# A change to a kernel

A Trainium2 kernel in raw Bass. Each change is traced through the code before it is run; then its result is given, and at the end why.

## The inputs

From the reference program:

~~~python
D_MODEL = 1024
BATCH = 1
SEQ = 512
DEPTH = 2
DEC_BATCH = 8
DEC_SEQ = 4
PAST_LEN = 2048
PAGE_SIZE = 128
N_EVEN = (DEPTH + 1) // 2
N_ODD = DEPTH // 2
D_SCONV = D_MODEL // 2
SCONV_W = 3
RET_HEADS = 4
RET_DK = (D_MODEL // 2) // RET_HEADS
RET_DV = RET_DK
RET_CHUNK = 128
ROPE_BASE = 10000.0
NSA_HEADS = 16
NSA_KV = 4
NSA_GROUP = NSA_HEADS // NSA_KV
NSA_DH = D_MODEL // NSA_HEADS
CMP_LEN = 32
CMP_STRIDE = 16
CMP_HIDDEN = 2 * NSA_DH
SLC_BLOCK = 64
SLC_TOPN = 16
WINDOW = 512
Q_BLOCK = 128
D_FF = 256 * ((8 * D_MODEL // 3 + 255) // 256)
FFN_W = 3
ALPHA = (2.0 * DEPTH) ** 0.25
BETA = (8.0 * DEPTH) ** -0.25
LN_EPS = 1e-5
NEG_INF = -1e30
FORCE_BONUS = 1e4
EVEN_SPLITS = [D_SCONV, D_SCONV, D_SCONV, RET_HEADS * RET_DK, RET_HEADS * RET_DK, RET_HEADS * RET_DV, RET_HEADS * RET_DV]
D_IN_EVEN = sum(EVEN_SPLITS)
D_MIX_EVEN = D_SCONV + RET_HEADS * RET_DV
ODD_SPLITS = [NSA_HEADS * NSA_DH] + [NSA_KV * NSA_DH] * 6 + [3 * NSA_HEADS]
~~~

The reference program's inputs, by name, type and shape:

~~~text
x_prompt: float32 [1, 512, 1024]
x_sample: float32 [8, 4, 1024]
state_sconv: float32 [1, 8, 2, 512]
state_ret: float32 [1, 8, 4, 128, 128]
cache_cmp_k: float32 [1, 160, 128, 4, 64]
cache_cmp_v: float32 [1, 160, 128, 4, 64]
cache_slc_k: float32 [1, 160, 128, 4, 64]
cache_slc_v: float32 [1, 160, 128, 4, 64]
cache_win_k: float32 [1, 8, 512, 4, 64]
cache_win_v: float32 [1, 8, 512, 4, 64]
state_ffn_conv: float32 [2, 8, 2, 2816]
page_table: int32 [8, 16]
w_in_even: float32 [1, 1024, 3584]
sconv_w: float32 [1, 3, 512]
sconv_b: float32 [1, 512]
ret_gn_g: float32 [1, 512]
w_out_even: float32 [1, 1024, 1024]
w_in_odd: float32 [1, 1024, 2608]
cmp_pe: float32 [1, 2, 32, 64]
cmp_w1: float32 [1, 2, 2048, 128]
cmp_w2: float32 [1, 2, 128, 64]
w_out_odd: float32 [1, 1024, 1024]
ln_mix_g: float32 [2, 1024]
ln_mix_b: float32 [2, 1024]
ffn_w_up: float32 [2, 1024, 5632]
ffn_conv_w: float32 [2, 3, 2816]
ffn_conv_b: float32 [2, 2816]
ffn_w_down: float32 [2, 2816, 1024]
ln_ffn_g: float32 [2, 1024]
ln_ffn_b: float32 [2, 1024]
~~~

## The kernel

This version passes the check below. Parts that the changes do not touch are left out, as marked.

~~~python
from contextlib import ExitStack
import numpy as np
import concourse.bass as bass
from concourse import mybir
F32 = mybir.dt.float32
F32R = mybir.dt.float32r
I32 = mybir.dt.int32
ALU = mybir.AluOpType
ACT = mybir.ActivationFunctionType
AX = mybir.AxisListType
MAP = 53080
D = 1024
SEQ, NB, NT = 512, 8, 4
NS = NB * NT
T = SEQ + NS
HT = T // 2
KC = D // 128
# ... lines 18 to 20 left out
PAST, PAGE = 2048, 128
NPG = PAST // PAGE
# ... lines 23 to 30 left out
ALPHA = 4.0 ** 0.25
# ... lines 32 to 45 left out
        self.sem, self.n = sem, len(names)
        self.index = {name: k for k, name in enumerate(names)}
    def at(self, name, r=0):
        return r * self.n + (self.index[name] + 1)
def layout_consts():
# ... lines 51 to 88 left out
    pair, b2, tt = t // 8, t // 4 % 2, t % 4
# ... lines 90 to 103 left out
KEEP = ["ident", "mean_d", "causal", "cmp_mask", "cmp_valid", "head_of_row", "token_of_row", "heads_sum",
# ... lines 105 to 107 left out
def build(nc, A):
    ctx = ExitStack()
    with ctx:
        def sem(name):
            return ctx.enter_context(nc.semaphore(name))
        ptab = ctx.enter_context(nc.sbuf_tensor("ptab", [1, NB * NPG], I32))
        ps = ctx.enter_context(nc.psum_tensor("ps", [128, 8, 512], F32))
        map_at = (nc.sbuf_base + 31) // 32 * 32
        WG = KC * 48
        BIG_AT = 2 * KC * T
        RING_AT = BIG_AT + 28 * T
        SLOTS_AT = RING_AT + 8 * 1024
        GATES_AT = SLOTS_AT + 4 * 4096
        REST_AT = GATES_AT + 2 * WG
        def place(name, start, end, dtype):
            return start, end, nc.alloc_sbuf_tensor_at(name, [128, end - start], dtype, offset=map_at + 4 * start)
        F = [place("big", BIG_AT, RING_AT, F32), place("ring", RING_AT, SLOTS_AT, F32), place("slots", SLOTS_AT, GATES_AT, F32),
             place("gates_w", GATES_AT, GATES_AT + WG, F32), place("rest", REST_AT, MAP, F32)]
# ... lines 126 to 131 stand in the diff
            return t[:, at - start:at - start + n]
        def alloc(n, base=None):
            b = top if base is None else base
            b[0] += n
            return span(F, b[0] - n, n)
        def as_f32(v):
            return v.bitcast(F32)
        def by_chunk(v, k):
            return v.rearrange("p (k t) -> p k t", k=k)
        xhs, xls = (by_chunk(span(R, k * KC * T, KC * T), KC) for k in range(2))
        big, bigs = (by_chunk(span(v, BIG_AT, 28 * T), 28) for v in (F, R))
        split = span(R, RING_AT, 4 * 1024).rearrange("p (s h n) -> p s h n", s=2, h=2)
        raw_at = RING_AT + 4 * 1024
        raw = [span(F, raw_at + (3 - s) * 1024, 1024) for s in range(4)]
        slots = span(F, SLOTS_AT, 4 * 4096).rearrange("p (s n) -> p s n", s=4)
        wg = span(F, GATES_AT, WG)
        wg_l, wg_h = (by_chunk(span(R, GATES_AT + k * WG, WG), KC) for k in range(2))
        y_at = GATES_AT - KC * T
        y = by_chunk(span(F, y_at, KC * T), KC)
# ... lines 151 to 156 stand in the diff
        K = {}
        at = 0
        for k in KEEP:
# ... lines 160 to 165 stand in the diff
        for k, n in VECS:
            K[k] = vec_all[:, at:at + n]
            at += n
# ... lines 169 to 171 left out
        e = [SLOTS_AT]
# ... lines 173 to 175 left out
        at = 0
# ... lines 177 to 182 left out
        rope_t = alloc(T, e)
# ... lines 184 to 215 left out
        ln_first, ln_shift_sum, ln_shift, ln_z01, ln_w = (
            sem(n) for n in ("ln_first", "ln_shift_sum", "ln_shift", "ln_z01", "ln_w"))
# ... lines 218 to 223 left out
        def half(v):
            return v.rearrange("p (h t) -> p h t", h=2)
# ... lines 226 to 228 left out
        def feed(eng, part, name, take, gap=None):
# ... lines 230 to 253 left out
        def pset(s):
            return ps[:, 2 * s:2 * s + 2, 0:HT]
        rope_pe = sem("rope_pe")
        RD = Steps(sem("rope_dve"), ["sin", "cos", "add"])
# ... lines 258 to 333 left out
        slot_in = [sem(f"slot_in{s}") for s in range(4)]
        kv_store = sem("kv_store")
        NP = Steps(sem("prep_pe"), ["gate", "gT", "grow", "V0", "V1", "V2", "V3", "F", "k1", "v1", "k2", "v2"])
        NA = Steps(sem("prep_act"), ["sig", "V0", "V2", "C", "Bk", "hk", "Bv", "hv"])
        ND = Steps(sem("prep_dve"), ["C", "X", "gtok", "gm", "grow", "V1", "V3", "F", "ca0", "cb0", "prek", "ca1", "cb1", "prev", "kcc", "vcc"])
# ... lines 339 to 350 left out
        half_of = [slice(0, 64), slice(64, 128)]
        q_in, out_free = sem("q_in"), sem("out_free")
        XP = Steps(sem("smp_pe"), ["ck0", "ck1", "k20", "k21", "sc", "cv0", "J", "v20", "ss0", "ss1", "ws", "cv1",
                                   "tc", "ts0", "ts1", "tw", "ts2", "ts3", "v21", "pv0", "pv1", "po"])
        XD = Steps(sem("smp_dve"), ["pre0", "pre1", "kc0", "kc1", "cmx", "crc", "cp", "pre2", "pj", "im", "sc1", "sc2",
                                    "eq", "tri", "r1", "gt", "r2", "rk", "mk", "cf", "pg", "vc0", "sv", "sf", "smx",
# ... lines 357 to 359 left out
        XQ = sem("qb_ready")
        win_in = sem("win_in")
# ... lines 362 to 367 stand in the diff
                                                               skip_runtime_bounds_check_because="a page table holds pages")
            for g, v in enumerate(pages):
                eng.dma_start(slots[:, slot, (first + g) * 256:(first + g + 1) * 256],
                              A[cache][bass.ds(v, 1), :, :].rearrange("a p n -> (a p) n")).then_inc(landed or slot_in[slot], 16)
        def key_pages(sp, r, last):
            def after(name):
                sp.wait_ge(XP.sem, XP.at(name, r))
                sp.sem_inc(turn, 1)
# ... lines 376 to 378 left out
            if not last:
                after("ss0")
                load_pages(sp, "cmp_k", 0, r, 0, ahead=1)
            after("cv1")
            load_pages(sp, "slc_v", 3, r, 1, 0, NPG // 2, landed=half_in)
            if not last:
                load_pages(sp, "cmp_k", 1, r, 1, ahead=1)
        def feed_in1(eng, part, take):
# ... lines 387 to 406 left out
        def NSA_PE(pe, product):
# ... lines 408 to 493 left out
            def o(R, u, i, gp):
# ... lines 495 to 505 left out
                if br:
                    blocks = slice(32 * i, 32 * i + 32)
# ... lines 508 to 511 left out
            def two_rounds(i, last):
                for gp in range(2):
                    end = last and gp == 1
                    R = i * 2 + gp
                    for u in U:
                        if u < 6:
                            s(R, u + 2, gp)
                        elif not end:
                            s(R, u + 2, 1 - gp)
                        t(R, u)
# ... lines 522 to 527 stand in the diff
            s(0, 1, 0)
            for h in range(2):
                pe.wait_ge(CD.sem, CD.at(f"mul{h}"))
                for q2 in range(2):
                    for g2 in range(2):
                        for gp in range(2):
                            tile = q2 * 4 + g2 * 2 + gp
                            mm = pe.transpose(ps[:, 4 + 2 * h + tile // 4, tile % 4 * 128:tile % 4 * 128 + 128],
                                              prob_c[:, h, g2, q2, 4 * gp:4 * gp + 4, :].rearrange("p x n -> p (x n)"), K["ident"])
                mm.then_inc(cmp_t, 1)
            pe.wait_ge(cmp_copy, 2)
            for i in range(4):
# ... lines 540 to 559 stand in the diff
                    pe.wait_ge(XA.sem, XA.at(f"h{b}", r))
                    hg = hid_s[b].rearrange("p (g h n) -> p g h n", g=2, h=2)
                    for g2 in range(2):
                        mm = pe.matmul(ps[64 * g2:64 * g2 + 64, 4, b * 256:b * 256 + 254].rearrange("p (g n) -> p g n", g=2),
# ... lines 564 to 577 stand in the diff
                    pe.wait_ge(XA.sem, XA.at(f"h{2 + b}", r))
                    for g in range(4):
                        mm = pe.matmul(ps[0:NCMP, 5, b * 256 + g * 64:b * 256 + g * 64 + 64], hid_s[b][:, g * 128:g * 128 + NCMP],
                                       w2[:, 1, :], start=True, stop=True)
                    mm.then_inc(XP.sem, 1)
                for b in range(2):
                    pe.wait_ge(slot_in[b], 256 * (2 + 2 * r))
                pages = [slots[:, b, :].rearrange("p (pg g n) -> p pg g n", pg=NPG, g=2) for b in range(2)]
                for t in (2, 3, 0, 1):
# ... lines 587 to 589 left out
                    for g in range(2):
                        for b in range(2):
                            pe.matmul(ps[64 * b:64 * b + 64, t, :].rearrange("p (pg n) -> p pg n", pg=4), qb[:, b, g, :],
# ... lines 593 to 612 left out
                pe.wait_ge(XD.sem, XD.at("pg", r))
                pe.transpose(ps[0:NCMP, 6, 256:384], pc[:, 0:NCMP], K["ident"]).then_inc(XP.sem, 1)
                pe.wait_ge(XD.sem, XD.at("sP", r))
                for q in range(4):
                    if q == 2:
# ... lines 618 to 620 left out
                        pe.transpose(ps[0:32, 4, 128:256], sc_w[:, 512:544], K["ident"]).then_inc(XP.sem, 1)
# ... lines 622 to 645 left out
                pe.wait_ge(slot_in[2], 256 * (2 + 2 * r))
                pe.wait_ge(slot_in[3], 384 * r + 384)
# ... lines 648 to 662 left out
            product("out1", lambda k: (bigs[:, ATT_H + k, :], bigs[:, ATT_L + k, :]), lambda k: pe.wait_ge(att_lo, 1 + k // 4), shift=2)
        def NSA_ACT(act, take, hi):
# ... lines 665 to 667 left out
            for t in (0, 2):
                act.wait_ge(NP.sem, NP.at(f"V{t}"))
                act.activation(v_nat_p[:, :, t, :], ps[:, t, :].rearrange("p (v n) -> p v n", v=2), ACT.Copy).then_inc(NA.sem, 1)
# ... lines 671 to 683 left out
            def q_copy(row, gp):
                act.activation(q_st[gp].unsqueeze(1), big[:, bass.ds(row, 1), 0:SEQ], ACT.Copy).then_inc(q_in, 1)
# ... lines 686 to 695 left out
            def ta(R, u):
# ... lines 697 to 699 left out
                act.activation(pt_b[u % 2][:, 0:8, :].rearrange("p (k t) n -> p k (t n)", k=2)[:, :, 0:n], ps[:, 5:7, 0:n],
                               ACT.Copy).then_inc(UN.sem["ta"], 1)
            def round_(i, gp, last):
                R = i * 2 + gp
                if gp == 0:
                    q_copy(i + 4, 1)
                elif not last:
                    q_copy(i + 1, 0)
                for u in U:
# ... lines 709 to 714 stand in the diff
            act.wait_ge(ND.sem, ND.at("vcc"))
            q_copy(0, 0)
            act.sem_inc(out_free, 1)
            act.sem_inc(UN.sem["ta"], LEAD["ta"])
# ... lines 719 to 722 left out
            for h in range(2):
                act.wait_ge(cmp_t, h + 1)
                act.activation(pt_cmp[:, 8 * h:8 * h + 8, :].rearrange("p (k t) n -> p k (t n)", k=2),
                               ps[:, 4 + 2 * h:6 + 2 * h, :], ACT.Copy).then_inc(cmp_copy, 1)
            e(0, 0)
            with act.Fori(0, 3) as i:
                round_(i, 0, False)
# ... lines 730 to 754 stand in the diff
                act.wait_ge(XP.sem, XP.at("tw", r))
                act.activation(pt4(4), ps[:, 5, :], ACT.Copy)
                act.activation(pt_fw[0:32, :], ps[0:32, 4, 128:256], ACT.Copy).then_inc(XA.sem, 1)
                act.wait_ge(XP.sem, XP.at("ts2", r))
                act.activation(pt4(2), ps[:, 2, :], ACT.Copy).then_inc(XA.sem, 1)
                act.wait_ge(XP.sem, XP.at("ts3", r))
                act.activation(pt4(3), ps[:, 3, :], ACT.Copy)
                act.activation(pt_fs[0:32, :], ps[0:32, 6, 384:512], ACT.Copy).then_inc(XA.sem, 1)
            with act.Fori(0, 4) as r:
                pair(r)
# ... lines 765 to 767 left out
            for u in range(2):
                act.activation(bigs[:, ATT_H + 4 * u:ATT_H + 4 * u + 4, :], big[:, 4 * u:4 * u + 4, :], ACT.Copy).then_inc(att_hi, 1)
            hi(PB["out1"] + 1, 1, PB["out1"] // 4 + 1)
        def NSA_DVE(ve, take, lo):
# ... lines 772 to 794 left out
            ve.tensor_reduce(growv, grow_m, AX.X, ALU.add).then_inc(ND.sem, 1)
# ... lines 796 to 798 left out
            ve.wait_ge(NP.sem, NP.at("F"))
            ve.tensor_copy(fresh_v[0:32, :, :], ps[0:32, 4, :].rearrange("p (v n) -> p v n", v=2)).then_inc(ND.sem, 1)
            ve.wait_ge(cmp_zero, 2)
            for v in range(2):
# ... lines 803 to 806 left out
                ve.tensor_tensor(cb, cb, ps[:, b0 + 1, 129:130], ALU.add).then_inc(ND.sem, 1)
# ... lines 808 to 810 left out
                ve.tensor_tensor(hid_p[:, :, 0:31], ps[:, (6, 0)[v], 0:128].rearrange("p (g n) -> p g n", g=4)[:, :, 0:31],
                                 bs_p[:, :, 1:32], ALU.add).then_inc(ND.sem, 1)
# ... lines 813 to 817 left out
            for h in range(2):
# ... lines 819 to 825 left out
                ve.tensor_tensor(rows_c[:, h, :, :], rows_c[:, h, :, :], nmax_c[:, h, :].unsqueeze(2).to_broadcast([128, 32, 32]),
                                 ALU.add).then_inc(CD.sem, 1)
# ... lines 828 to 836 left out
            def a(R, u):
# ... lines 838 to 841 left out
                ve.tensor_tensor(d, d, K["causal"].unsqueeze(1).to_broadcast([128, 2, 128]), ALU.add).then_inc(UN.sem["dm"], 1)
                UN.done(ve, "dm", R, u)
                ve.tensor_reduce(nmax[:, br, :], ps[:, 2 * br:2 * br + 2, 0:n], AX.X, ALU.max, negate=True).then_inc(UN.sem["mx"], 1)
            def b(i, gp, u):
                R = i * 2 + gp
# ... lines 847 to 851 left out
                ve.tensor_tensor(fac[:, br, :].unsqueeze(1), fac[:, br, :].unsqueeze(1),
                                 gtok[:, qt, bass.ds(i + 4 * gp, 1), 2 * br:2 * br + 2], ALU.mult).then_inc(UN.sem["fa"], 1)
# ... lines 854 to 858 left out
            def round_(i, gp, last):
                R = i * 2 + gp
                for u in U:
# ... lines 862 to 875 stand in the diff
                    if c >= 2:
                        ve.wait_ge(XP.sem, XP.at(f"k2{b}", r))
                    ve.tensor_tensor(hid_s[b].rearrange("p (g n) -> p g n", g=4)[:, :, 0:NCMP],
                                     ps[:, 2 * b, :].rearrange("p (g n) -> p g n", g=4)[:, :, 0:NCMP],
                                     bs_s[b].rearrange("p (g n) -> p g n", g=4)[:, :, 1:NC], ALU.add).then_inc(XD.sem, 1)
# ... lines 881 to 896 stand in the diff
                step("im", ve.tensor_reduce(score, pj[:, 0:132].rearrange("p (m n) -> p m n", n=4), AX.X, ALU.add))
                step("sc1", ve.tensor_tensor(score, score, pj[:, 4:136].rearrange("p (m n) -> p m n", n=4)[:, :, 0], ALU.add))
                step("sc2", ve.tensor_tensor(score, score, K["bonus"], ALU.add))
# ... lines 900 to 903 left out
                step("r1", ve.tensor_reduce(rank_a, cmpx, AX.X, ALU.add))
                step("gt", ve.tensor_tensor(cmpx, other, own, ALU.is_gt))
                step("r2", ve.tensor_reduce(rank_b, cmpx, AX.X, ALU.add))
                step("rk", ve.tensor_tensor(rank_a, rank_a, rank_b, ALU.add))
                step("mk", ve.tensor_scalar(rank_a, rank_a, TOPN - 0.5, NEG, ALU.is_gt, ALU.mult))
                step("cf", ve.tensor_copy(s_fac[:, 0:1].unsqueeze(1), growv[:, 0:1, bass.ds(r, 1)]))
                ve.tensor_scalar(pc[:, 0:NCMP], pc[:, 0:NCMP], s_fac[:, 0:1], None, ALU.mult).then_inc(XD.sem, 1)
# ... lines 911 to 916 stand in the diff
                                 ps[:, 0:4, :].rearrange("p k (m n) -> p (k m) n", n=64),
                                 rank_a[:, 0:32].unsqueeze(2).to_broadcast([128, 32, 64]), ALU.add).then_inc(XD.sem, 1)
# ... lines 919 to 924 stand in the diff
                step("wf", ve.tensor_tensor(sc_w[:, 512:544].unsqueeze(1), ps[:, 7, 256:288].unsqueeze(1), fm, ALU.add))
                ve.tensor_reduce(s_nm[:, 2:3], sc_w, AX.X, ALU.max, negate=True).then_inc(XD.sem, 1)
                for k, (name, buf) in enumerate((("s", sc_s), ("w", sc_w))):
                    f = s_fac[:, 1 + k:2 + k]
                    ve.wait_ge(XA.sem, XA.at(name + "e", r))
# ... lines 930 to 940 stand in the diff
                src = ps[:, 7, 256:512].rearrange("p (G b g h j t) -> p G b g h j t", G=2, b=2, g=2, h=2, j=4)
                for g in range(2):
                    for h in range(2):
# ... lines 944 to 951 stand in the diff
                ve.tensor_tensor(bigs[:, ATT_L + 4 * u:ATT_L + 4 * u + 4, :], big[:, 4 * u:4 * u + 4, :],
                                 as_f32(bigs[:, ATT_H + 4 * u:ATT_H + 4 * u + 4, :]), ALU.subtract).then_inc(att_lo, 1)
            lo(PB["out1"] + 1, 1, None)
        def NSA_POOL(po, stores, hist_store):
            po.wait_ge(ln_x, 16)
            po.dma_start(w1, A["w1"]).then_inc(w1_in, 16)
# ... lines 958 to 964 left out
            po.wait_ge(ND.sem, ND.at("F"))
# ... lines 966 to 973 left out
            po.sem_inc(smp_zero, 1)
            def pair(r):
                prev = not (isinstance(r, int) and r == 0)
                if prev:
                    po.wait_ge(XP.sem, XP.at("pv1", r - 1))
                    po.wait_ge(win_out, 128 * r)
                for g in range(2):
                    for h in range(2):
                        src = big[64 * h:64 * h + 64, 4 * g:4 * g + 4, bass.ds(SEQ + r * 8, 8)].rearrange("p j (b t) -> p b j t", b=2)
                        c0 = g * 32 + h * 16
                        op = po.tensor_copy(qb[64 * h:64 * h + 64, :, g, c0:c0 + 16].rearrange("p b (j t) -> p b j t", j=4), src)
                op.then_inc(XQ, 1)
                for b in range(2):
                    load_pages(po, "cmp_v", 2 + b, r, b)
                for b in range(2):
                    po.dma_start(win_k[:, b, :, :], A["win_k"][bass.ds(r * 2 + b, 1), :, :, :].rearrange("a p g n -> (a p) g n")).then_inc(win_in, 16)
                    for q in range(2):
                        po.dma_start(big[:, 12 + 2 * b + q, 0:512].rearrange("p (t n) -> p t n", t=2),
                                     A["win_v"][bass.ds(r * 2 + b, 1), 2 * q:2 * q + 2, :, :].rearrange("a t p n -> p (a t) n")).then_inc(win_in, 16)
                def selected(b):
                    po.wait_ge(XP.sem, XP.at(f"cv{b}", r))
                    po.sem_inc(turn_v, 1)
                    load_pages(po, "slc_v", 2 + b, r, b, (0, NPG // 2)[b], (NPG, NPG // 2)[b])
                selected(0)
                po.wait_ge(win_in, 96 * (r + 1))
                po.sem_inc(turn_v, 1)
                for b in range(2):
                    po.dma_start(A["o_win_k"][bass.ds(r * 2 + b, 1), :, :, 0:W - NT].rearrange("a p g n -> (a p) g n"),
                                 win_k[:, b, :, NT:W]).then_inc(win_out, 16)
                    ov = A["o_win_v"][bass.ds(r * 2 + b, 1), :, :]
                    wv = big[:, 12 + 2 * b:14 + 2 * b, 0:512]
                    po.dma_start(ov[:, 0:124, :].rearrange("a p n -> (a p) n"), wv[NT:128, 0, 0:256]).then_inc(win_out, 16)
                    po.dma_start(ov[:, 124:252, :].rearrange("a p n -> (a p) n"), wv[:, 0, 256:512]).then_inc(win_out, 16)
                    po.dma_start(ov[:, 252:508, :].rearrange("a (t p) n -> p (a t) n", t=2),
                                 wv[:, 1, :].rearrange("p (t n) -> p t n", t=2)).then_inc(win_out, 16)
                selected(1)
# ... lines 1010 to 1017 left out
        def _(sp):
# ... lines 1019 to 1022 left out
            def stream(name, first=False):
                w = A["w_" + name]
                count = dict((g[0], g[1]) for g in GEMMS)[name]
                if name.startswith("down"):
                    with sp.Fori(0, 2) as i:
                        for q in range(12):
                            m, part = q // 3, q % 3
# ... lines 1030 to 1059 left out
            sp.wait_ge(out_done, 16 * (KC // 2))
        @block.tensor
        def _(pe):
# ... lines 1063 to 1073 left out
            def product(name, rhs, ready=None, gap=None, shift=None):
                count = dict((g[0], g[1]) for g in GEMMS)[name]
                if name.startswith("down"):
                    layer = int(name[-1])
                    for i in range(2):
                        for q in range(12):
                            m, part = q // 3, q % 3
# ... lines 1081 to 1181 left out
            def sample_outputs_gap():
# ... lines 1183 to 1185 left out
                for h in range(RH):
# ... lines 1187 to 1189 left out
                    for b in range(NB):
                        cs = slice(h * 32 + b * NT, h * 32 + b * NT + NT)
# ... lines 1192 to 1205 left out
                        pe.wait_ge(RD.sem, RD.at("add", 7))
# ... lines 1207 to 1255 left out
        def _(act):
# ... lines 1257 to 1331 left out
            def norm(r, name):
                pp = 3 if name.startswith("down") else 1
                shift, delta = ln_row(r, 3), ln_row(r, 0)
# ... lines 1335 to 1405 left out
        def _(ve):
            def lo(n, s, turn, size=1024):
                ve.wait_ge(w_hi, n + 1)
                ve.tensor_tensor(split[:, s % 2, 1, 0:size], raw[s][:, 0:size], as_f32(split[:, s % 2, 0, 0:size]),
                                 ALU.subtract).then_inc(w_lo, 1)
            def take_odd(name, i, s, scale=None):
                ve.wait_ge(pieces, PB[name] + i * 4 + (s + 1))
                dst = big[:, bass.ds(i * 4 + s, 1), :].rearrange("p a (h t) -> p (a h) t", h=2)
                if scale is None:
                    ve.tensor_copy(dst, pset(1)).then_inc(freed[1], 1)
                else:
                    ve.tensor_scalar(dst, pset(1), scale, None, ALU.mult).then_inc(freed[1], 1)
            lo(0, 0, 1)
            for k in range(KC):
                ve.wait_ge(x0_hi, k + 1)
                ve.tensor_tensor(xls[:, k, :], big[:, 20 + k, :], as_f32(xhs[:, k, :]), ALU.subtract).then_inc(x0_lo, 1)
# ... lines 1422 to 1426 left out
            def rope_gap(n):
                ve.wait_ge(rope_pe, n + 1)
                if n:
                    ve.wait_ge(RD.sem, RD.at("add", n - 1))
# ... lines 1431 to 1434 left out
                ve.tensor_tensor(big[:, n, :], big[:, n, :], rope_t, ALU.add).then_inc(RD.sem, 1)
# ... lines 1436 to 1464 left out
            def retention_gap(g):
# ... lines 1466 to 1472 left out
                elif g < 12:
                    if g == 4:
                        ve.wait_ge(RD.sem, RD.at("add", 7))
# ... lines 1476 to 1488 left out
            def new_states(h):
                for u in range(2):
# ... lines 1491 to 1493 left out
                    ve.scalar_tensor_tensor(out=st, in0=st, scalar=float(gam4[h]),
                                            in1=ps[:, (2 * h + u) % 2, :].rearrange("p (b e) -> p b e", b=4),
                                            op0=ALU.mult, op1=ALU.add).then_inc(st_s, 1)
# ... lines 1497 to 1499 left out
            ve.tensor_tensor(bigs[:, MIX_L[0]:MIX_L[3] + 1, :], big[:, HZ:HZ + 4, :], as_f32(bigs[:, MIX_H:MIX_H + 4, :]),
                             ALU.subtract).then_inc(mix_lo, 1)
            ve.wait_ge(wg_hi, 1)
            ve.tensor_tensor(wg_l.rearrange("p k n -> p (k n)"), wg, as_f32(wg_h.rearrange("p k n -> p (k n)")), ALU.subtract).then_inc(wg_lo, 1)
            def head_lo(h):
                ve.wait_ge(mix_hi, 2 + h)
                ve.tensor_tensor(bigs[:, MIX_L[4 + h], :], big[:, QZ + h, :], as_f32(bigs[:, MIX_H + 4 + h, :]),
                                 ALU.subtract).then_inc(mix_lo, 1)
            def gn_center(h):
                o = big[:, QZ + h, :]
                ve.wait_ge(GN["mean"], h + 1)
                ve.tensor_tensor(half(o), half(o), ps[:, 4:6, 0:HT], ALU.subtract).then_inc(GN["cen"], 1)
# ... lines 1512 to 1534 left out
            head_lo(RH - 1)
            def norm(r, name):
                pp = 3 if name.startswith("down") else 1
                shift = ln_row(r, 3)
                def first_rows(m):
                    ve.wait_ge(pieces, PB[name] + (m + 1) * pp)
# ... lines 1541 to 1549 stand in the diff
                    ve.scalar_tensor_tensor(out=y[:, m, :], in0=as_f32(xhs[:, m, :]), scalar=float(ALPHA), in1=y[:, m, :],
                                            op0=ALU.mult, op1=ALU.add).then_inc(ln_w, 1)
                for n in range(8 * pp):
# ... lines 1553 to 1559 left out
                    else:
                        ve.wait_ge(pieces, PB[name] + (m + 1) * pp)
                        ve.wait_ge(ln_w, 12 * r + 2 * (m - 2) + 2)
                        ve.tensor_tensor(half(y[:, m, :]), half(y[:, m, :]), pset(m % 2), ALU.add).then_inc(freed[m % 2], 1)
                    if m == 1:
                        ve.wait_ge(ln_shift, r + 1)
                        ve.wait_ge(ln_first, 2 * r + 2)
                        for k in range(2):
                            ve.tensor_tensor(y[:, k, :], y[:, k, :], shift, ALU.subtract).then_inc(ln_z01, 1)
# ... lines 1569 to 1572 left out
                ve.tensor_tensor(half(ln_row(r, 1)), ps[:, 6:8, 0:HT], half(shift), ALU.subtract).then_inc(ln_v, 1)
# ... lines 1574 to 1576 left out
                for m in range(KC + 1):
                    if m < KC:
                        if m < CEN_POOL:
                            ve.wait_ge(ln_cen_pool, CEN_POOL * r + m + 1)
                        else:
                            ve.wait_ge(ln_cen, (KC - CEN_POOL) * r + m - CEN_POOL + 1)
                        ve.scalar_tensor_tensor(out=y[:, m, :], in0=y[:, m, :], scalar=K["ln_g"][:, 8 * r + m:8 * r + m + 1],
                                                in1=ln_row(r, 1), op0=ALU.mult, op1=ALU.mult).then_inc(ln_nrm, 1)
                    if m and r < 3:
                        ve.wait_ge(ln_hi, 8 * r + m)
                        ve.scalar_tensor_tensor(out=xls[:, m - 1, :], in0=y[:, m - 1, :], scalar=K["ln_b"][:, 8 * r + m - 1:8 * r + m],
                                                in1=as_f32(xhs[:, m - 1, :]), op0=ALU.add, op1=ALU.subtract).then_inc(ln_x, 1)
                    if CEN_POOL <= m + 2 < KC:
                        ve.wait_ge(ln_delta, r + 1)
                        ve.tensor_tensor(y[:, m + 2, :], y[:, m + 2, :], ln_row(r, 0), ALU.subtract).then_inc(ln_cen, 1)
                if r < 3:
                    lo(*next_piece(name, 8 * pp - 1))
            def ffn(layer):
# ... lines 1595 to 1597 left out
                def row(jb, u, peeled):
# ... lines 1599 to 1606 left out
                    ve.tensor_scalar(c, a[:, 0:CO], w[:, 0:1], w[:, 3:4], ALU.mult, ALU.add).then_inc(fd.sem, 1)
                    for q in (1, 2):
                        ve.wait_ge(fd.sem, fd.at(f"c{q - 1}", j + base))
                        ve.scalar_tensor_tensor(out=c, in0=a[:, q:q + CO], scalar=w[:, q:q + 1], in1=c,
                                                op0=ALU.mult, op1=ALU.add).then_inc(fd.sem, 1)
# ... lines 1612 to 1615 left out
                    ve.tensor_tensor(half(h), half(ffn_g[:, u, :]), pset(1), ALU.mult).then_inc(freed[1], 1)
                    ve.wait_ge(hid_hi, j + base + 1)
                    ve.tensor_tensor(hid_l[:, bass.ds(j, 1), :], h.unsqueeze(1), as_f32(bigs[:, bass.ds(j, 1), :]),
                                     ALU.subtract).then_inc(hid_lo, 1)
# ... lines 1620 to 1634 left out
        def _(po):
# ... lines 1636 to 1642 left out
            for c in range(4):
# ... lines 1644 to 1653 left out
                po.tensor_scalar(conv_c[:, 0:CO], conv_u[:, 0:CO], sw[:, c, 0:1], sw[:, c, 3:4], ALU.mult, ALU.add).then_inc(ya.sem, 1)
                for q in (1, 2):
                    po.tensor_scalar(conv_d, conv_u[:, q:q + CO], sw[:, c, q:q + 1], None, ALU.mult).then_inc(ya.sem, 1)
                    po.wait_ge(ya.sem, ya.at(f"t{q}", c))
                    po.tensor_tensor(conv_c[:, 0:CO], conv_c[:, 0:CO], conv_d, ALU.add).then_inc(ya.sem, 1)
# ... lines 1659 to 1740 left out
def kernel(**inputs):
# ... lines 1742 to 1796 left out
    R = run_bass_kernel_spmd(nc, [arrays], core_ids=[0]).results[0]
    R = {n: np.asarray(R["out_" + n]) for n in OUTS}
    yT = R["o_x"].transpose(2, 1, 0).reshape(T, D)
    def conv_states(v, n):
        rows = v.transpose(2, 1, 0).reshape(18, n)
# ... lines 1802 to 1815 left out
~~~

## The check

Each version is built for the chip and then run in the instruction-level simulator with its race detector on. The run must end, and the outputs must be finite and agree with the reference within bounds. A version can fail by a data race, a semaphore race, a deadlock, NaN or inf, wrong values, a read of memory that it has not written, or a refusal by the build. The simulator fills memory that was never written with NaN and refuses most reads of bytes that still belong to an earlier tile.

## Change 1, to the kernel above

~~~diff
--- before.py
+++ after.py
@@ -126,6 +126,10 @@
         R = [place("x_parts", 0, BIG_AT, F32R), place("big_parts", BIG_AT, RING_AT, F32R),
              place("piece_parts", RING_AT, RING_AT + 4 * 1024, F32R), place("hidden_parts", SLOTS_AT, SLOTS_AT + FC * T, F32R),
              place("gates_w_low", GATES_AT, GATES_AT + WG, F32R), place("gates_w_high", GATES_AT + WG, REST_AT, F32R)]
+        chunk_at = [RING_AT + 7 * 1024, RING_AT + 7 * 1024 + 512, GATES_AT, REST_AT + 2 * 64 + 2 * 128]
+        chunk_hi = [place(f"chunk_hi{k}", at, at + 512, F32R)[2] for k, at in enumerate(chunk_at)]
+        slots_low = place("slots_low", SLOTS_AT, GATES_AT, F32R)[2]
+        x_sum = place("x_sum", 0, KC * T, F32)[2]
         top = [REST_AT]
         def span(regions, at, n):
             start, _, t = next(v for v in regions if v[0] <= at and at + n <= v[1])
@@ -151,6 +155,10 @@
         hid_l = by_chunk(span(R, SLOTS_AT, FC * T), FC)
         assert SLOTS_AT + FC * T <= y_at
         w1 = span(F, BIG_AT + 20 * T, 4096).rearrange("p (v n) -> p v n", v=2)
+        w1_h, w1_l = (span(R, at, 4096).rearrange("p (v n) -> p v n", v=2) for at in (KC * T, BIG_AT + 20 * T))
+        w1_pieces, w1_h_pieces, w1_l_pieces = (v.rearrange("p v (k n) -> p (v k) n", n=512) for v in (w1, w1_h, w1_l))
+        x_rows = by_chunk(x_sum, KC)
+        chunk_hi = [v.rearrange("p (pg n) -> p pg n", n=32) for v in chunk_hi]
         w2 = alloc(2 * 64).rearrange("p (v n) -> p v n", v=2)
         keep_w = sum(CONSTS[k].shape[1] for k in KEEP)
         keep_all = alloc(keep_w)
@@ -160,6 +168,7 @@
             n = CONSTS[k].shape[1]
             K[k] = keep_all[:, at:at + n]
             at += n
+        assert KEEP[:6] == ["ident", "mean_d", "causal", "cmp_mask", "cmp_valid", "head_of_row"]
         vec_w = sum(n for _, n in VECS)
         vec_all = alloc(vec_w)
         at = 0
@@ -362,6 +371,12 @@
         win_out = sem("win_out")
         smp_zero = sem("smp_zero")
         half_in = sem("half_in")
+        x_whole, w1_hi, w1_lo = sem("x_whole"), sem("w1_hi"), sem("w1_lo")
+        chunk_high, chunk_low, chunk_free = sem("chunk_high"), sem("chunk_low"), sem("chunk_free")
+        CHUNKS = {"ck0": 0, "ck1": 8, "cv0": 16, "cv1": 24}
+        def chunk_rows(v, name):
+            sl = CHUNKS[name] // 8
+            return v.rearrange("p (s n) -> p s n", s=4)[:, sl, :].rearrange("p (pg c n) -> p c pg n", pg=NPG, c=8)
         def load_pages(eng, cache, slot, r, b, first=0, count=NPG, ahead=0, landed=None):
             _, pages = nc.values_load_multi_w_load_instructions(ptab[0:1, bass.ds(r * 32 + (32 * ahead + b * NPG + first), count)],
                                                                engines=(eng.engine,), min_val=0, max_val=NPHYS - 1,
@@ -522,6 +537,7 @@
                         if u:
                             o(R, u - 1, i, gp)
                     o(R, 7, i, gp)
+            pe.sem_inc(chunk_free, 4)
             pe.sem_inc(UN.sem["o"], LEAD["o"])
             pe.sem_inc(UN.sem["t"], LEAD["t"])
             s(0, 0, 0)
@@ -540,20 +556,26 @@
                 two_rounds(i, i == 3)
             def pair(r):
                 prev = not (isinstance(r, int) and r == 0)
-                def compress(v, b, parts=(0, 1)):
-                    sl = 2 * v + b
-                    if 0 in parts:
-                        pe.wait_ge(slot_in[sl], 384 * r + 256 if sl == 3 else 256 * (1 + 2 * r))
-                    rows = slots[:, sl, :].rearrange("p (pg c g n) -> p pg c g n", pg=NPG, c=8, g=4)
-                    for part in parts:
-                        dst = ps[:, 2 * b + part, :].rearrange("p (g pg n) -> p pg g n", g=4, pg=NPG)
-                        for c in range(8):
-                            mm = pe.matmul(dst, w1[:, v, (part * 8 + c) * 128:(part * 8 + c + 1) * 128], rows[:, :, c, :, :],
-                                           start=c == 0, stop=c == 7)
-                    if 1 in parts:
+                def compress(v, b, cs=range(8)):
+                    name = ("ck0", "ck1", "cv0", "cv1")[2 * v + b]
+                    dst = [ps[:, 2 * b + part, :].rearrange("p (g pg n) -> p pg g n", g=4, pg=NPG) for part in range(2)]
+                    for c in cs:
+                        n = 32 * r + (CHUNKS[name] + c + 1)
+                        high = chunk_hi[c % 4].rearrange("p pg (g n) -> p pg g n", g=4)
+                        low = chunk_rows(slots_low, name)[:, c, :, :].rearrange("p pg (g n) -> p pg g n", g=4)
+                        wc = [slice((part * 8 + c) * 128, (part * 8 + c + 1) * 128) for part in range(2)]
+                        pe.wait_ge(chunk_high, n)
+                        for part in range(2):
+                            pe.matmul(dst[part], w1_h[:, v, wc[part]], high, start=c == 0, stop=False)
+                            pe.matmul(dst[part], w1_l[:, v, wc[part]], high, start=False, stop=False)
+                        pe.wait_ge(chunk_low, n)
+                        pe.matmul(dst[0], w1_h[:, v, wc[0]], low, start=False, stop=c == 7).then_inc(chunk_free, 1)
+                        mm = pe.matmul(dst[1], w1_h[:, v, wc[1]], low, start=False, stop=c == 7)
+                    if 7 in cs:
                         mm.then_inc(XP.sem, 1)
                 if not prev:
                     pe.wait_ge(smp_zero, 3)
+                    pe.wait_ge(w1_lo, 8)
                 for b in range(2):
                     compress(0, b)
                 for b in range(2):
@@ -564,14 +586,15 @@
                                        w2[:, 0, :], hg[:, :, g2, 0:NCMP], start=True, stop=True)
                     mm.then_inc(XP.sem, 1)
                     if b == 0:
-                        compress(1, 0, (0,))
+                        compress(1, 0, range(4))
+                compress(1, 0, range(4, 6))
                 pe.wait_ge(XQ, 1 + r)
                 pe.wait_ge(XD.sem, XD.at("kc1", r))
                 for b in range(2):
                     for g in range(2):
                         mm = pe.matmul(ps[64 * b:64 * b + 64, 6, 0:NCMP], qb[:, b, g, :], kcc[:, b, g, 0:NCMP], start=g == 0, stop=g == 1)
                 mm.then_inc(XP.sem, 1)
-                compress(1, 0, (1,))
+                compress(1, 0, range(6, 8))
                 pe.wait_ge(XD.sem, XD.at("cp", r))
                 pe.matmul(ps[:, 6, 128:128 + NCMP], K["heads_sum"], pc[:, 0:NCMP], start=True, stop=True).then_inc(XP.sem, 1)
                 def values(b):
@@ -709,6 +732,9 @@
                     if not last or u < 7:
                         e(R, u + 1)
                     ta(R, u)
+                    if u == 3:
+                        act.wait_ge(x_whole, R + 1)
+                        act.activation(w1_h_pieces[:, bass.ds(R, 1), :], w1_pieces[:, bass.ds(R, 1), :], ACT.Copy).then_inc(w1_hi, 1)
                 UN.done(act, "o", R, 7)
                 act.sem_inc(turn_a, 1)
                 act.activation(big[:, bass.ds(i + 4 * gp, 1), 0:SEQ], ps[:, 7, :].unsqueeze(1), ACT.Copy).then_inc(out_free, 1)
@@ -730,25 +756,45 @@
                 round_(i, 1, False)
             round_(3, 0, False)
             round_(3, 1, True)
+            def high(r, name, *cs):
+                sl = CHUNKS[name] // 8
+                rows = chunk_rows(span(F, SLOTS_AT, 4 * 4096), name)
+                for c in cs:
+                    if c == 0:
+                        act.wait_ge(slot_in[sl], 384 * r + 256 if sl == 3 else 256 * (1 + 2 * r))
+                    act.wait_ge(chunk_free, 32 * r + (CHUNKS[name] + c + 1))
+                    act.activation(chunk_hi[c % 4], rows[:, c, :, :], ACT.Copy).then_inc(chunk_high, 1)
             def pair(r):
-                def first(c):
+                def first(c, between=()):
                     b = c % 2
                     act.wait_ge(XP.sem, XP.at(("ck0", "ck1", "cv0", "cv1")[c], r))
                     if c >= 2:
                         act.wait_ge(XD.sem, XD.at(f"pre{c - 2}", r))
                     act.activation(bs_s[b], ps[:, 2 * b + 1, :], ACT.Identity, bias=cbias[:, c // 2:c // 2 + 1]).then_inc(XA.sem, 1)
+                    if between:
+                        high(r, *between)
                     act.wait_ge(XD.sem, XD.at(f"pre{c}", r))
                     h = hid_s[b].rearrange("p (g n) -> p g n", g=4)[:, :, 0:NCMP]
                     act.activation(h, h, ACT.Gelu_apprx_tanh).then_inc(XA.sem, 1)
-                first(0)
+                high(r, "ck0", *range(8))
+                high(r, "ck1", 0, 1, 2, 3)
+                first(0, ("ck1", 4, 5))
+                high(r, "ck1", 6, 7)
+                high(r, "cv0", 0, 1, 2, 3)
                 first(1)
+                high(r, "cv0", 4, 5, 6, 7)
+                high(r, "cv1", 0, 1)
                 act.wait_ge(XD.sem, XD.at("cmx", r))
                 act.activation(pc[:, 0:NCMP], ps[:, 6, 0:NCMP], ACT.Exp, bias=s_nm[:, 0:1], accum_out=s_sum[:, 0:1]).then_inc(XA.sem, 1)
+                high(r, "cv1", 2, 3)
                 first(2)
+                high(r, "cv1", 4, 5)
                 act.wait_ge(XD.sem, XD.at("smx", r))
                 act.activation(sc_s, sc_s, ACT.Exp, bias=s_nm[:, 1:2], accum_out=s_sum[:, 1:2]).then_inc(XA.sem, 1)
+                high(r, "cv1", 6)
                 act.wait_ge(XD.sem, XD.at("wmx", r))
                 act.activation(sc_w, sc_w, ACT.Exp, bias=s_nm[:, 2:3], accum_out=s_sum[:, 2:3]).then_inc(XA.sem, 1)
+                high(r, "cv1", 7)
                 first(3)
                 act.wait_ge(XP.sem, XP.at("tc", r))
                 act.activation(pt_c[0:NCMP, :], ps[0:NCMP, 6, 256:384], ACT.Copy).then_inc(XA.sem, 1)
@@ -862,14 +908,29 @@
                     b(i, gp, u)
                     if not last or u < 6:
                         a(R, u + 2)
+                ve.wait_ge(w1_hi, R + 1)
+                ve.tensor_tensor(w1_l_pieces[:, bass.ds(R, 1), :], w1_pieces[:, bass.ds(R, 1), :],
+                                 as_f32(w1_h_pieces)[:, bass.ds(R, 1), :], ALU.subtract).then_inc(w1_lo, 1)
+                if not last:
+                    whole_row(R + 1)
+            def whole_row(m):
+                ve.tensor_tensor(x_rows[:, bass.ds(m, 1), :], as_f32(xhs)[:, bass.ds(m, 1), :], as_f32(xls)[:, bass.ds(m, 1), :],
+                                 ALU.add).then_inc(x_whole, 1)
+            def low(r, name, *cs):
+                low_rows, rows = chunk_rows(slots_low, name), chunk_rows(span(F, SLOTS_AT, 4 * 4096), name)
+                for c in cs:
+                    ve.wait_ge(chunk_high, 32 * r + (CHUNKS[name] + c + 1))
+                    ve.tensor_tensor(low_rows[:, c, :, :], rows[:, c, :, :], as_f32(chunk_hi[c % 4]), ALU.subtract).then_inc(chunk_low, 1)
             a(0, 0)
             a(0, 1)
+            whole_row(0)
             with ve.Fori(0, 3) as i:
                 round_(i, 0, False)
                 round_(i, 1, False)
             round_(3, 0, False)
             round_(3, 1, True)
-            def pair(r):
+            low(0, "ck0", 0, 1, 2, 3)
+            def pair(r, last):
                 def pre(c):
                     b = c % 2
                     ve.wait_ge(XA.sem, XA.at(f"B{c}", r))
@@ -881,16 +942,24 @@
                 def step(name, op):
                     op.then_inc(XD.sem, 1)
                     ve.wait_ge(XD.sem, XD.at(name, r))
+                low(r, "ck0", 4, 5, 6, 7)
+                low(r, "ck1", 0, 1, 2, 3)
                 pre(0)
+                low(r, "ck1", 4, 5, 6, 7)
+                low(r, "cv0", 0, 1, 2, 3)
                 pre(1)
+                low(r, "cv0", 4, 5)
                 for b in range(2):
                     ve.wait_ge(XP.sem, XP.at("k21", r))
                     ve.tensor_copy(kcc[:, b, :, 0:NCMP], ps[:, 4, b * 256:b * 256 + 254].rearrange("p (g n) -> p g n", g=2)).then_inc(XD.sem, 1)
+                low(r, "cv0", 6, 7)
+                low(r, "cv1", 0)
                 ve.wait_ge(XP.sem, XP.at("sc", r))
                 ve.tensor_reduce(s_nm[:, 0:1], ps[:, 6, 0:NCMP], AX.X, ALU.max, negate=True).then_inc(XD.sem, 1)
                 ve.wait_ge(XA.sem, XA.at("ce", r))
                 step("crc", ve.reciprocal(s_fac[:, 0:1], s_sum[:, 0:1]))
                 ve.tensor_scalar(pc[:, 0:NCMP], pc[:, 0:NCMP], s_fac[:, 0:1], None, ALU.mult).then_inc(XD.sem, 1)
+                low(r, "cv1", 1, 2)
                 pre(2)
                 ve.wait_ge(XP.sem, XP.at("J", r))
                 step("pj", ve.tensor_copy(pj[:, 1:1 + NCMP], ps[:, 6, 128:128 + NCMP]))
@@ -911,6 +980,7 @@
                 def values(b):
                     ve.wait_ge(XP.sem, XP.at(f"v2{b}", r))
                     ve.tensor_copy(vcc[0:NCMP, b, :], ps[0:NCMP, 5, b * 256:b * 256 + 256]).then_inc(XD.sem, 1)
+                low(r, "cv1", 3)
                 values(0)
                 ve.wait_ge(XP.sem, XP.at("ss1", r))
                 ve.tensor_tensor(sc_s[:, 0:2048].rearrange("p (m n) -> p m n", n=64),
@@ -919,6 +989,7 @@
                 fm = K["fresh_mask"].rearrange("p (w t) -> p w t", w=4)[:, bass.ds(r, 1), :]
                 step("sf", ve.tensor_tensor(sc_s[:, 2048:2080].unsqueeze(1), ps[:, 4, 0:32].unsqueeze(1), fm, ALU.add))
                 ve.tensor_reduce(s_nm[:, 1:2], sc_s, AX.X, ALU.max, negate=True).then_inc(XD.sem, 1)
+                low(r, "cv1", 4, 5)
                 ve.wait_ge(XP.sem, XP.at("ws", r))
                 ve.tensor_tensor(sc_w[:, 0:32], ps[:, 5, 0:32], K["win_mask"], ALU.add)
                 ve.tensor_copy(sc_w[:, 32:512], ps[:, 5, 32:512]).then_inc(XD.sem, 1)
@@ -930,11 +1001,14 @@
                     step(name + "rc", ve.reciprocal(f, s_sum[:, 1 + k:2 + k]))
                     step(name + "fa", ve.tensor_tensor(f.unsqueeze(1), f.unsqueeze(1), growv[:, 1 + k:2 + k, bass.ds(r, 1)], ALU.mult))
                     ve.tensor_scalar(buf, buf, f, None, ALU.mult).then_inc(XD.sem, 1)
+                    low(r, "cv1", 6 + k)
                 pre(3)
                 for q in range(2):
                     ve.wait_ge(XP.sem, XP.at(f"ts{q}", r))
                     ve.tensor_copy(pt4(q), ps[:, q, :]).then_inc(XD.sem, 1)
                 values(1)
+                if not last:
+                    low(r + 1, "ck0", 0, 1, 2, 3)
                 ve.wait_ge(XP.sem, XP.at("pv1", r))
                 ve.tensor_copy(sc_w[:, 0:256], ps[:, 7, 0:256]).then_inc(XD.sem, 1)
                 ve.wait_ge(XP.sem, XP.at("po", r))
@@ -944,8 +1018,9 @@
                         dst = big[64 * h:64 * h + 64, 4 * g:4 * g + 4, bass.ds(SEQ + r * 8, 8)]
                         op = ve.tensor_copy(dst.rearrange("p j (b t) -> p b j t", b=2), src[64 * h:64 * h + 64, g, :, g, h, :, :])
                 op.then_inc(XD.sem, 1)
-            with ve.Fori(0, 4) as r:
-                pair(r)
+            with ve.Fori(0, 3) as r:
+                pair(r, False)
+            pair(3, True)
             lo(PB["out1"], 0, None)
             for u in range(2):
                 ve.wait_ge(att_hi, u + 1)
@@ -1541,9 +1616,18 @@
                     ve.scalar_tensor_tensor(out=half(y[:, m, :]), in0=half(as_f32(xhs[:, m, :])), scalar=float(ALPHA), in1=pset(m),
                                             op0=ALU.mult, op1=ALU.add).then_inc(freed[m], 1)
                     ve.wait_ge(freed[m], SB[name] + 1)
+                    if r == 2:
+                        ve.sem_inc(ln_first, 1)
+                        return
                     ve.scalar_tensor_tensor(out=y[:, m, :], in0=as_f32(xls[:, m, :]), scalar=float(ALPHA), in1=y[:, m, :],
                                             op0=ALU.mult, op1=ALU.add).then_inc(ln_first, 1)
                 def shifted(m):
+                    if r == 2:
+                        ve.scalar_tensor_tensor(out=y[:, m, :], in0=as_f32(xhs[:, m, :]), scalar=float(ALPHA), in1=shift,
+                                                op0=ALU.mult, op1=ALU.subtract).then_inc(ln_w, 1)
+                        ve.wait_ge(ln_w, 12 * r + 2 * (m - 2) + 1)
+                        ve.sem_inc(ln_w, 1)
+                        return
                     ve.scalar_tensor_tensor(out=y[:, m, :], in0=as_f32(xls[:, m, :]), scalar=float(ALPHA), in1=shift,
                                             op0=ALU.mult, op1=ALU.subtract).then_inc(ln_w, 1)
                     ve.wait_ge(ln_w, 12 * r + 2 * (m - 2) + 1)
~~~

### Trace

1. The hunks in order.
 - Places: `chunk_hi` 0 to 3, `slots_low`, `x_sum`, all overlays.
 - Views: `w1_h` at KC*T, `w1_l` over `w1`, piece views, `x_rows`.
 - An assert on the first six KEEP names.
 - Six semaphores, the `CHUNKS` offsets and `chunk_rows`.
 - PE: `pe.sem_inc(chunk_free, 4)`; `compress` becomes three F32R products per chunk and part, with cv0 cut 4/2/2.
 - ACT: `w1_h` pieces at u == 3, and `high` calls among the pair's steps.
 - DVE: `w1_l` pieces, `whole_row`, `low` calls; the last pair is peeled.
 - Norm 2: the `xls` terms are dropped in `first_rows` and `shifted`.

2. Addresses in words. T=544, KC*T=4352, BIG_AT=8704, RING_AT=23936, SLOTS_AT=32128, GATES_AT=48512, WG=384, REST_AT=49280. The chunks are 31104..31616, 31616..32128, 48512..49024 and 49664..50176. The first two fill `raw[0]`. The third lies in the gate weights (48512..49280). The fourth starts after w2 (128), ident (128) and mean_d (128), so exactly at `causal`. `ident` and `mean_d`, both needed later, survive. No top pointer moves.

3. Does chunk 3 reach past `head_of_row`? It covers 512 words over causal, cmp_mask, cmp_valid and head_of_row. Causal is 128 wide (`to_broadcast([128, 2, 128])`). The other widths are in left-out lines, so an overrun is not shown. Causal's last reader is DVE's `a` in round 7. ACT writes chunk 3 only after `UN.done(act, "o", R, 7)`, which follows that unit's whole chain.

4. Is `raw[0]` still wanted? The out1 weights use it from `lo(PB["out1"], 0, None)`. In `key_pages` SP waits on `cv1` in every pair, the last included. If SP streams out1 after that loop, the load follows the last chunk read. SP's order is in left-out lines, as is any buffer placed in the ring; nothing printed collides.

5. Does `w1_h` destroy xls rows too early? Piece R covers 512R..512R+512 past KC*T; rows 0..R of xls end at 544(R+1). For R=0, 512 against 544; for R=3, 2048 against 2176; for R=7, 4096 against 4352. ACT waits `x_whole >= R + 1`, so rows 0..R are summed. DVE does row 0 before the loop and row R+1 at the end of round R while `not last`: rows 1..7. Eight rows, eight pieces.

6. Can that handshake lock? In round R ACT at u == 3 needs x_whole R+1, given by DVE before its round R. DVE needs w1_hi R+1 only after its eight b steps, and ACT gives it at u == 3. No cycle. `w1_l` overwrites `w1` with the same element positions, after ACT has read the piece. PE's reads of w1 for the prompt feed kcc and vcc, and ACT waits `vcc` before the rounds. PE's first pair waits `w1_lo` 8, which equals the count.

7. Shapes. `chunk_rows` gives [128, 16, 32] per c, and a chunk is 16 by 32. The moving operand is 16 x 4 x 8 = 512 columns, one bank. The destination order pg, g, n matches. Each operand pair is F32R on both sides, written by ACT or DVE through F32R names. Parts 0 and 1 use banks 2b and 2b+1, so their interleaved groups do not clear each other's written bits, which the Trainium skill's PSUM page makes per bank and quadrant. start is only on the first matmul of c=0; stop is on the last of c=7.

8. cv0's part 1 now starts after k20, earlier than before. Who reads bank 1? ACT's B0 reads it, DVE's pre0 waits for B0, h0 waits for pre0 and PE waits h0 before k20. That chain closes it.

9. `chunk_free`. It starts at 4. ACT for index j waits 32r+j+1, so chunk j-4 must be freed. The increment sits on the part 0 low matmul, issued after all four high matmuls; the Trainium skill's tensor page says that matmuls complete in program order, so the high reads are over. DVE's read of the chunk is covered by PE's wait on `chunk_low`. The part 1 low matmul reads only the slot. At r=1, j=0 the wait is 33, which needs 29 chunks freed, index 28 included, the previous tenant of chunk 0.

10. Deadlock, run by index.
 - ACT ck0 0..7 and ck1 0..3 need up to index 7 freed. DVE has low 0..3 before the pair, then 4..11, then pre(0). Fine.
 - ACT B0, then 12, 13 (free 8, 9), then waits pre0. DVE's pre(0) needs only B0.
 - ACT 14, 15, 16..19 need 10..15 freed. DVE does 12..19 before pre(1). PE reaches cv0 0..3 after k20, whose h0 is done.
 - ACT after first(1): 20..23, then 24, 25 need 20, 21 freed. PE runs cv0 4, 5 before waiting kc1, and DVE gives 20, 21 before the kc copies.
 - ACT waits cmx. DVE does 22, 23, 24 before waiting sc; all have their highs. After ce, ACT 26, 27 need 22, 23 freed, which PE does right after sc. DVE 25, 26, then pre(2), whose B2 needs cv0.
 - ACT 28, 29 need 24, 25 freed, hence PE's cv1, after ws. DVE reaches low 28, 29 after smx and before waiting ws.

11. Could PE's cv1 wait on a DVE step after that low? Its banks are 2 and 3, read by DVE at `sv`, before smx. The exact waits stand in the left-out lines 593 to 612; nothing printed forms a cycle. Onward: ACT 30 after the s exponential needs 26 freed; DVE does low 30 after `se`. ACT 31 follows the w exponential; DVE does low 31 after `we`, then pre(3) with B3 after high 31. All orders match.

12. Carry to the next pair. DVE waits highs 32(r+1)+1..4 before pv1 of r. ACT gets there after ts3, with all 32 chunks free and slot 0 reloaded by SP after ss0. PE's pv1 needs none of this. The last pair is peeled with `if not last`. At r=2 it calls low(3, ...), and pair 3 then does 4..7. No chunk is missed or doubled.

13. Slots. `low` writes in place, each c after ACT's copy of it. Reloads of slots 2 and 3 wait cv0 and cv1, after the last low matmul. For slots 0 and 1 the first reload's waits are in left-out lines. ACT's slot_in thresholds are the ones that PE used, and PE reads the slot only behind chunk_high and chunk_low.

14. Norm 2 is out1. `xhs` now holds the full sum, so ALPHA*xhs alone is the residual. In `first_rows` the wait on freed precedes `sem_inc(ln_first, 1)`; in `shifted` two increments per row are kept, the second after waiting for the write. Counts agree with `12 * r + 2 * (m - 2) + 2`. No other printed reader uses the old xls.

15. Weighing. Every chain in the printed lines closes, and the arithmetic keeps high*high, low*high and high*low. The riskiest access is ACT rewriting a `chunk_hi` buffer, closed by `act.wait_ge(chunk_free, 32 * r + (CHUNKS[name] + c + 1))`. What remains is unseen tenants of `raw[0]` and the constants' widths. The forecast is a pass.

Verdict before the run: it passes the check (chance of passing: 73 in 100).

### Result

The version read memory that it had not written, or went out of bounds.

~~~text
RuntimeError: Attempt to read data for sbuf tensor x_parts_54 (id: 12) accessed memory that's potentially conflicting with
  - x_sum_65 (line 123, 
~~~

## Trying a fix

The message says that a read through `x_parts` (id 12) met bytes claimed by `x_sum`; it is cut after line 123, the `place` line, so the reading instruction is not named. `x_sum` covers words 0 to 4352, the bytes of `xhs`. `whole_row` reads `xhs` and `xls` row m and writes the sum through `x_rows`, for rows 0 to 7, so `x_sum` then owns all eight rows. Norm 2 comes later and its `first_rows` and `shifted` still read `as_f32(xhs[:, m, :])`, an `x_parts` view. The `x_rows` store set this off. A repair must read the sum under the name that wrote it, in both helpers. Writing it through `x_parts` instead would either round it to F32R or put plain F32 writes in a tensor of matmul operands.

~~~diff
--- before.py
+++ after.py
@@ -1614,5 +1614,5 @@
                 def first_rows(m):
                     ve.wait_ge(pieces, PB[name] + (m + 1) * pp)
-                    ve.scalar_tensor_tensor(out=half(y[:, m, :]), in0=half(as_f32(xhs[:, m, :])), scalar=float(ALPHA), in1=pset(m),
+                    ve.scalar_tensor_tensor(out=half(y[:, m, :]), in0=half((x_rows if r == 2 else as_f32(xhs))[:, m, :]), scalar=float(ALPHA), in1=pset(m),
                                             op0=ALU.mult, op1=ALU.add).then_inc(freed[m], 1)
                     ve.wait_ge(freed[m], SB[name] + 1)
@@ -1624,5 +1624,5 @@
                 def shifted(m):
                     if r == 2:
-                        ve.scalar_tensor_tensor(out=y[:, m, :], in0=as_f32(xhs[:, m, :]), scalar=float(ALPHA), in1=shift,
+                        ve.scalar_tensor_tensor(out=y[:, m, :], in0=x_rows[:, m, :], scalar=float(ALPHA), in1=shift,
                                                 op0=ALU.mult, op1=ALU.subtract).then_inc(ln_w, 1)
                         ve.wait_ge(ln_w, 12 * r + 2 * (m - 2) + 1)
~~~

Both printed readers of the summed rows now use `x_rows`, with the same bytes, shape and F32 type, and no semaphore count or address moves. Norms 0, 1 and 3 keep `x_parts`, which owns the rows again once norm 2 has written `xhs` anew. The remaining risk is a reader of the old `xhs` in left-out lines, or a later fault that the refusal hid. A pass is more likely than not. Chance of passing: 77 in 100.

The patched version passed the check.

The run confirms that reading the summed rows as `x_rows` satisfies the check. The patch only quiets it: both names reach the same bytes, and no order, count or overlap changes. The patched version was not run on a chip. The two edits were not tested separately. That norm 2 gives the rows back to `x_parts` by writing `xhs` anew rests on left-out lines.

## Why change 1 failed

The rule that decides the case is the check's refusal to read bytes that belong to another tile: a bitcast changes the dtype, not the tensor. Before the change nothing printed wrote the `xhs` rows under a second name, so `as_f32(xhs)` in the norm read its own tensor.

Within `whole_row`, each row reads its own `xhs` row before writing it, so those reads precede the change of owner.

On a chip both names are the same address and both are read as fp32, and the counts of step 14 hold. The bytes read would be the same sum, so only the checker objects (not run); the repair satisfies the check without changing the data.

The trace in hindsight. Step 14 went wrong over the name, not over the bytes: "`xhs` now holds the full sum, so ALPHA*xhs alone is the residual." It reasoned by address and assumed that a write through `x_sum` counts as a write of `x_parts`. Asking under which name the bytes of row 0 were last written would have shown the fault.

Step 2 computed the addresses of the four chunks but never listed `x_sum` at word 0 against `x_parts`. Step 7 did look at names, but only for dtype ("through F32R names"), not for ownership. Step 15 then ranked `chunk_hi` reuse as the riskiest access and left the norm's reads across two names unmentioned.

The patched version keeps the handshakes that steps 5, 6, 9 and 10 trace, and it passed, so the runs do not contradict their counts.

To carry over. When a change lays a new tensor over an old one and writes through it, check that each later read of those bytes goes through the name that wrote them last; a bitcast of the old name does not count.
